# A change to a kernel

A Trainium2 kernel in raw Bass. Each change is traced through the code before it is run; then its result is given, and at the end why.

## The inputs

From the reference program:

~~~python
D_MODEL = 1024
BATCH = 1
SEQ = 1024
DEPTH = 1
MEM_LEN = 256
RW_HEADS = 8
RW_HEAD_DIM = 64
RW_WIDTH = RW_HEADS * RW_HEAD_DIM
DECAY_LORA = 64
AAA_LORA = 64
GATE_LORA = 128
RW_COLS = 3 * RW_WIDTH + DECAY_LORA + AAA_LORA + GATE_LORA
GN_EPS = 64e-5
ML_HEADS = 4
ML_HEAD_DIM = 128
ML_WIDTH = ML_HEADS * ML_HEAD_DIM
ML_CONV = 4
ML_CHUNK = 64
ML_COLS = 4 * ML_WIDTH + 2 * ML_HEADS
ML_NORM_EPS = 1e-6
IN_COLS = RW_COLS + ML_COLS + 2 * D_MODEL
D_FF = 2816
FFN_HALF = 0.5
XA_HEADS = 4
XA_HEAD_DIM = D_MODEL // XA_HEADS
NORM_EPS = 1e-5
kernel_name = "hybrid_rwkv7_mlstm_macaron_memxattn"
~~~

The reference program's inputs, by name, type and shape:

~~~text
x: float32 [1, 1024, 1024]
mem: float32 [1, 256, 1024]
ffn1_norm: float32 [1, 1024]
ffn1_w_gate: float32 [1, 1024, 2816]
ffn1_w_up: float32 [1, 1024, 2816]
ffn1_w_down: float32 [1, 2816, 1024]
mix_norm: float32 [1, 1024]
w_in: float32 [1, 1024, 5896]
rw_mu: float32 [1, 1792]
rw_w0: float32 [1, 512]
rw_w2: float32 [1, 64, 512]
rw_a0: float32 [1, 512]
rw_a2: float32 [1, 64, 512]
rw_g2: float32 [1, 128, 512]
rw_k_k: float32 [1, 512]
rw_k_a: float32 [1, 512]
rw_r_k: float32 [1, 8, 64]
rw_gn_w: float32 [1, 512]
rw_gn_b: float32 [1, 512]
ml_conv_w: float32 [1, 4, 1024]
ml_conv_b: float32 [1, 1024]
ml_i_b: float32 [1, 4]
ml_f_b: float32 [1, 4]
ml_norm: float32 [1, 512]
w_up_rw: float32 [1, 512, 1024]
w_up_ml: float32 [1, 512, 1024]
w_out: float32 [1, 1024, 1024]
xa_norm: float32 [1, 1024]
mem_norm: float32 [1, 1024]
xa_wq: float32 [1, 1024, 1024]
xa_wkv: float32 [1, 1024, 2048]
xa_wo: float32 [1, 1024, 1024]
ffn2_norm: float32 [1, 1024]
ffn2_w_gate: float32 [1, 1024, 2816]
ffn2_w_up: float32 [1, 1024, 2816]
ffn2_w_down: float32 [1, 2816, 1024]
final_norm: float32 [1024]
~~~

## The kernel

This version passes the check below. Parts that the changes do not touch are left out, as marked.

~~~python
from contextlib import ExitStack, nullcontext
import numpy as np
import concourse.bass as bass
from concourse import mybir
P = 128
D = 1024
T = 1024
KD = D // P
HALF = 512
NHALF = T // HALF
MEM = 256
FF = 2816
FFC = FF // P
FF_PARTS = (8, 8, 6)
SEG = 128
NSEG = T // SEG
NH = 8
HD = 64
# ... lines 19 to 59 left out
        self.sem, self.names, self.n = sem, names, len(names)
# ... lines 61 to 90 left out
def layer_kernel(nc, a, out):
    ctx = ExitStack()
    sems = {}
    def sem(name):
        if name not in sems:
            sems[name] = ctx.enter_context(nc.semaphore(name))
        return sems[name]
# ... lines 98 to 109 left out
    top = {}
    def place(group, after, name, shape, dt=F32):
        at = top.get(group, top[after] if after else base)
        size = int(np.prod(shape[1:])) * 4
        top[group] = at + (size + 63) // 64 * 64
        assert top[group] <= end, (group, name, top[group] - end)
        return nc.alloc_sbuf_tensor_at(name, shape, dt, offset=at)
# ... lines 117 to 122 left out
    raw = place("common", "small", "raw", [P, 2, KD * P])
    whi = place("common", "small", "whi", [P, 2, KD * P], F32R)
    wlo = place("common", "small", "wlo", [P, 2, KD * P], F32R)
# ... lines 126 to 137 left out
        at = top[first] + byte
        assert at + int(np.prod(shape[1:])) * 4 <= edge
        return nc.alloc_sbuf_tensor_at(name, shape, dt, offset=at)
    ROW = 4 * T
    nt_a, nms_a = inside("x", 6 * ROW, "nt_a", [P, T]), inside("x", 7 * ROW, "nms_a", [P, T])
    nrm = nc.alloc_sbuf_tensor_at("nrm", [P, T], F32, offset=top["x"] + 9 * ROW)
    dead = base + 4 * C_LOW
    nt_b = nc.alloc_sbuf_tensor_at("nt_b", [P, T], F32, offset=dead)
    nms_b = nc.alloc_sbuf_tensor_at("nms_b", [P, T], F32, offset=dead + ROW)
    assert dead + 2 * ROW <= base + 4 * NCONST
# ... lines 148 to 165 left out
    levels_at = top["mix"]
    Wr = mix("Wr", (P, NH, SEG), F32R)
    Qr = nc.alloc_sbuf_tensor_at("Qr", [P, NH, SEG], F32R, offset=levels_at)
    cum = nc.alloc_sbuf_tensor_at("cum", [P, RC, DEC], F32, offset=levels_at)
    masked_at = top["mix"]
    AL = mix("AL", (P, 2, NH, SEG), F32R)
    ksq, ssc, rinv, nw = (nc.alloc_sbuf_tensor_at(n, [P, RC, SEG], F32, offset=masked_at + k * 4 * RC * SEG)
# ... lines 173 to 180 left out
    gtoks = nc.alloc_sbuf_tensor_at("gtoks", [P, NSEG * MH], F32, offset=(base + 4 * C_SEL + 31) // 32 * 32)
# ... lines 182 to 184 left out
    CN = mix("CN", (P, 2, MH, SEG))
    ifr, brow, nrow, mrow, arow, erow, grow = (
        nc.alloc_sbuf_tensor_at(n, [MH, T], F32, offset=top["x"] + k * ROW)
        for k, n in enumerate(("ifr", "brow", "nrow", "mrow", "arow", "erow", "grow")))
    assert top["proj"] <= top["x"]
    top["fill"] = top["mix"]
    hq = place("fill", None, "hq", [P, HROWS, HALF], F32R)
    assert top["fill"] >= top["x"] + 10 * ROW
    gw = place("fill", None, "gw", [P, 2, 2, KD * P], F32R)
    ev = place("fill", None, "ev", [P, 2, HALF])
    graw = nc.alloc_sbuf_tensor_at("graw", [P, 2, KD * P], F32, offset=top["x"] + 7 * ROW)
    assert top["fill"] <= edge, top["fill"] - edge
# ... lines 197 to 201 left out
    h_at = top["common"] - 2 * KD * ROW
    def in_h(byte, name, shape, dt=F32):
        assert byte + int(np.prod(shape[1:])) * 4 <= 2 * KD * ROW
        return nc.alloc_sbuf_tensor_at(name, shape, dt, offset=h_at + byte)
    KB = 1024
    qT = in_h(0, "qT", [P, KD, T])
    kTx = in_h(32 * KB, "kTx", [P, KD, MEM])
    vx = in_h(40 * KB, "vx", [P, 2, D])
    memhi = in_h(48 * KB, "memhi", [P, KD, MEM], F32R)
    memlo = in_h(56 * KB, "memlo", [P, KD, MEM], F32R)
    qs = in_h(48 * KB, "qs", [P, KD, SEG])
# ... lines 213 to 218 stand in the diff
    memr = nc.alloc_sbuf_tensor_at("memr", [P, 3, MEM], F32, offset=dead + 4 * KB)
    G = [nc.alloc_psum_tensor(f"G{n}", [P, NHALF, HALF], F32) for n in range(4)]
    def flat(ap):
        return ap.rearrange("p a b -> p (a b)")
    def con(col, n=P, rows=P):
        return cst[0:rows, col:col + n]
# ... lines 225 to 229 left out
    credit = 64
    consts_in = sem("consts_in")
    x_in = sem("x_in")
    xc_in = [sem(f"xc_in{n}") for n in range(KD)]
    vec_in = sem("vec_in")
    nr_made = sem("nr_made")
    f_silu = sem("f_silu")
    f_scaled = sem("f_scaled")
    xr_in = sem("xr_in")
# ... lines 239 to 244 stand in the diff
    act_free = sem("act_free")
    dve_free = sem("dve_free")
    phase_end = sem("phase_end")
    dve_seq = sem("dve_seq")
    act_seq = sem("act_seq")
# ... lines 250 to 303 left out
    for f in (1, 2):
        if f == 2:
            stream += [(["rw_in"], PLAIN, 8, 0), (["rw_in"], RW_UNITS - PLAIN, 8, PLAIN), (["ml_in"], 2 * MH, 8, 0),
                       (["if_in"], 1, 8, 0), (["ml_in"], MH, 8, 2 * MH), (["ml_in"], MH, 8, 3 * MH), (["up"], KD, 8, 0), (["w_out"], KD, 8, 0), (["wq"], KD, 8, 0),
                       (["wkv"], 2 * KD, 8, 0), (["wo"], KD, 8, 0)]
        first = 0
        for part, c_ in enumerate(FF_PARTS):
            stream.append(([f"wg{f}", f"wu{f}"], c_, 8, first))
            stream.append(([f"wd{f}_{part}"], KD, c_, 0))
# ... lines 313 to 322 left out
    class Count:
# ... lines 324 to 326 left out
        def advance(self, unit=0, act=0, dve=0, a=0, z=0, norm=0, norms=0):
            self.unit += unit
            self.act += act
            self.dve += dve
            self.a += a
            self.z += z
            self.norm += norm
            self.norms += norms
# ... lines 335 to 340 left out
    def pipelined(eng, iteration, ahead=None):
# ... lines 342 to 347 left out
        else:
            iteration(0, True, False)
            with eng.Fori(1, NSEG) as i:
                iteration(i, True, True)
        iteration(NSEG, False, True)
    def bank_act(n):
        return G[n % 2]
# ... lines 355 to 357 left out
    def _(sp):
        def segment(ap, i):
            return ap.rearrange("u p t -> p u t")[:, :, bass.ds(i * SEG, SEG)]
        def decays(i):
            for n, dst in enumerate((argb, Eb, nmb)):
                src = rows_d[n][:, bass.ds(i * SEG, SEG)].partition_broadcast(P)
                sp.dma_start(dst[:], src).then_inc(bc_in, 16)
        def gate_weights(f):
            k = f % 2
            sp.dma_start(gw[:, k].rearrange("p s c -> p (s c)").bitcast(F32), gw_d[f % GATES]).then_inc(gw_in[k], 16)
        def tokens(h):
            sp.dma_start(hq[:].rearrange("p n t -> p (n t)").bitcast(F32), h_d[h]).then_inc(hq_in, 16)
        def segment_io(i):
            more = i < NSEG - 1
            for r in range(PER_SEG):
                f = i * PER_SEG + r
                sp.wait_ge(fill_made, f + 1)
                if f + 2 < GATES * NHALF:
                    gate_weights(f + 2)
                sp.wait_ge(ev_made, f + 2)
# ... lines 378 to 380 left out
                sp.dma_start(gates_u[f % GATES][:, h * HALF:(h + 1) * HALF], ev[:, r % 2]).then_inc(ev_out[r % 2], 16)
                if r == 0 and more:
                    sp.wait_ge(*f_dve.at("Mu", i))
                    sp.dma_start(zs[:], segment(zrw_d, i + 1)).then_inc(zs_in, 16)
                    sp.wait_ge(*m_dve.at("qe", i))
                    sp.dma_start(zm[:, 0:3 * MH], segment(zml_d[0:3 * MH], i + 1)).then_inc(zm_in, 16)
            sp.wait_ge(*m_pool.at("y3", i))
            sp.dma_start(segment(y_d[RC:KD], i), myo[:]).then_inc(ym_out, 16)
            if more:
                decays(i + 1)
                sp.dma_start(zm[:, 3 * MH:], segment(zml_d[3 * MH:], i + 1)).then_inc(zo_in, 16)
            if i * PER_SEG + PER_SEG == GATES:
                sp.wait_ge(hq_in, 2 * 16)
                sp.sem_inc(hq_ok, NSEG // 2)
        def mixers_io():
            sp.wait_ge(phase_end, 3 * MIX_FREE)
            sp.dma_start(zs[:], segment(zrw_d, 0)).then_inc(zs_in, 16)
            sp.wait_ge(rows_out, 3 * 16)
            decays(0)
            sp.dma_start(zm[:, 0:3 * MH], segment(zml_d[0:3 * MH], 0)).then_inc(zm_in, 16)
            sp.wait_ge(h_out, (2 * NHALF + 1) * 16)
            tokens(0)
            for k in range(2):
                sp.wait_ge(gw_out[k], (GATES // 2 + 1) * 16)
                gate_weights(k)
            sp.dma_start(zm[:, 3 * MH:], segment(zml_d[3 * MH:], 0)).then_inc(zo_in, 16)
            sp.wait_ge(hq_in, 16)
            sp.sem_inc(hq_ok, NSEG // 2)
            for i in range(NSEG):
                segment_io(i)
            sp.wait_ge(phase_end, 3 * MIX_DONE)
        for k in range(2):
            sp.sem_inc(gw_out[k], 16)
            sp.sem_inc(ev_out[k], 16)
        for names, n, tiles, first, u0 in runs():
            w, m = tiles * P, len(names)
            def load(k, name, idx, u):
                sp.wait_ge(split_made, u + (credit - 1))
                sp.dma_start(raw[:, k, 0:w], a[name][idx]).then_inc(raw_in[k], 16)
            def store_split(k, g):
                sp.wait_ge(gate_split, g * 2 + 6)
# ... lines 422 to 427 stand in the diff
                for r in range(rounds):
                    for j, name in enumerate(names):
                        o = r * m + j
                        load((u0 + o) % 2, name, i * rounds + (r + first), i * (rounds * m) + (u0 + o))
                    if stage is not None:
                        g = i * rounds + (r + stage)
                        if peeled and r == 0:
                            sp.wait_ge(nrm_made, 1)
                        sp.wait_ge(gate_split, g * 2 + 2)
                        sp.dma_start(graw[:, r], a["gates_in"][g]).then_inc(graw_in[r], 16)
                        if not (peeled and r == 0):
                            store_split(1 - r, g - 1)
            if stage == 0:
                body(0, True)
                with sp.Fori(1, n // rounds) as i:
                    body(i, False)
            else:
                with loop(sp, n // rounds) as i:
# ... lines 446 to 449 left out
    def _(pool):
        pool.sem_inc(split_made, credit)
        pool.sem_inc(hi_made, credit)
# ... lines 453 to 455 left out
        tt = nc.gpsimd.tensor_tensor
        def copies(col):
            return con(col).unsqueeze(1).to_broadcast([P, NH, P])
        def ahead(i):
# ... lines 460 to 462 left out
            tt(ksq[:], kk[:], kk[:], ALU.mult).then_inc(*l_pool.sig("sq"))
        def iteration(i, front, back, more=True):
# ... lines 465 to 491 left out
            pool.wait_ge(*m_act.at("D", i))
# ... lines 493 to 495 left out
            tt(Tr[:], copies(C_ID), AL[:, 0].bitcast(F32), ALU.subtract).then_inc(*F.sig("T0"))
# ... lines 497 to 511 left out
            tt(Uf[:], copies(C_ID), Ur[:].bitcast(F32), ALU.subtract).then_inc(*F.sig("IU"))
            if more:
                ahead(i + 1)
            pool.wait_ge(*m_dve.at("y1", i))
            tt(hm[:], hm[:], vbc("ml_norm", SEG), ALU.mult).then_inc(*M.sig("y2"))
            pool.wait_ge(*M.at("y2", i))
            pool.wait_ge(ym_out, i * 16 + 16)
            pool.wait_ge(zo_in, i * 16 + 16)
# ... lines 520 to 527 stand in the diff
                nc.gpsimd.tensor_tensor(whi[:, k, 0:w], raw[:, k, 0:w], zero[:].to_broadcast([P, w]),
                                        ALU.add).then_inc(hi_made, 1)
                pool.wait_ge(hi_made, u + (credit + 1))
                nc.gpsimd.tensor_tensor(wlo[:, k, 0:w], raw[:, k, 0:w], whi[:, k, 0:w].bitcast(F32),
                                        ALU.subtract).then_inc(split_made, 1)
            def gate_split_unit(k, g, turn):
# ... lines 534 to 537 left out
                tt(gw[:, k, 1], graw[:, k], gw[:, k, 0].bitcast(F32), ALU.subtract).then_inc(gate_split, 1)
            if names == ["up"]:
                pool.wait_ge(phase_end, 3 * MIX_READY)
                pipelined(pool, iteration, ahead)
            stage = staged.get((names[0], first))
            rounds = 2 if total > 1 else 1
# ... lines 544 to 550 stand in the diff
    def _(pe):
        c = Count()
        pe.sem_inc(unit_used, credit)
        for s in PE_STEPS:
            pe.sem_inc(s.sem, s.n)
        def tile3(dst, k, t, hi, lo, start, stop):
            wh, wl = whi[:, k, t * P:(t + 1) * P], wlo[:, k, t * P:(t + 1) * P]
            nc.tensor.matmul(dst, wh, hi, start=start, stop=False)
            nc.tensor.matmul(dst, wh, lo, start=False, stop=False)
            return nc.tensor.matmul(dst, wl, hi, start=False, stop=stop)
        def product(bank, k, tiles, hi, lo, chunk_ready=None):
            if chunk_ready:
                for n, t in enumerate(tiles):
                    chunk_ready(t)
                    for h in range(NHALF):
                        cols = slice(h * HALF, (h + 1) * HALF)
                        last = tile3(bank[:, h, :], k, t, hi[:, n, cols], lo[:, n, cols], n == 0, n == len(tiles) - 1)
                return last
            for h in range(NHALF):
                cols = slice(h * HALF, (h + 1) * HALF)
                for n, t in enumerate(tiles):
                    last = tile3(bank[:, h, :], k, t, hi[:, n, cols], lo[:, n, cols], n == 0, n == len(tiles) - 1)
            return last
        def unit_ready(u):
            pe.wait_ge(split_made, u + (credit + 1))
        def act_bank(n):
            pe.wait_ge(act_free, n + (credit - 1))
        def dve_bank(n):
            pe.wait_ge(dve_free, n + (credit - 1))
        def pairs(n, first, body):
            if first:
                body(0, True)
                with pe.Fori(1, n // 2) as i:
# ... lines 584 to 587 left out
        def gemm(n, by, tiles=8, hi=hhi, lo=hlo, chunk_ready=None, after_first=None):
            count = c.act if by == "act" else c.dve
            def body(i, first):
                for r in range(min(n, 2)):
                    (act_bank if by == "act" else dve_bank)(i * 2 + (count + r))
                    unit_ready(i * 2 + (c.unit + r))
                    bank = (bank_act if by == "act" else bank_dve)(count + r)
                    product(bank, (c.unit + r) % 2, range(tiles), hi, lo,
                            chunk_ready if first and r == 0 else None).then_inc(unit_used, 1)
# ... lines 597 to 599 left out
            c.advance(unit=n, act=n if by == "act" else 0, dve=n if by == "dve" else 0)
        def norm(acc, width):
            c.sq += 4
            c.norms += 1
            pe.wait_ge(*nsq_dve.at("add1", c.sq - 1))
            pe.wait_ge(consts_in, CONSTS * 16)
            dve_bank(c.dve)
            cols = min(width, HALF)
            for h in range(width // cols):
                last = nc.tensor.matmul(bank_dve(c.dve)[:, h, 0:cols], con(C_ONES), acc[:, h * cols:(h + 1) * cols],
# ... lines 610 to 614 left out
        def ffn(nt):
            for part, n in enumerate(FF_PARTS):
                def body(i, first):
                    for r in range(2):
                        act_bank(i * 2 + (c.act + r))
                        unit_ready(i * 4 + (c.unit + 2 * r))
                        product(bank_act(c.act + r), (c.unit + 2 * r) % 2, range(KD), hhi, hlo,
                                norm_chunk if first and r == 0 else None).then_inc(unit_used, 1)
# ... lines 623 to 627 left out
                        product(bank_dve(c.dve + r), (c.unit + 2 * r + 1) % 2, range(KD), hhi,
                                hlo).then_inc(unit_used, 1)
# ... lines 630 to 643 left out
        def iteration(i, front, back, more=True):
# ... lines 645 to 680 left out
            if front:
                gates(3)
                pe.wait_ge(*f_act.at("Zc", i - 1))
                pe.wait_ge(*l_pool.at("sq", i))
# ... lines 685 to 765 left out
            for n in range(1, LEVELS):
# ... lines 767 to 786 left out
                if n == 3:
                    pe.wait_ge(*m_act.at("aden", i))
                    for h in range(MH):
                        dst = m0[:, h * SEG:(h + 1) * SEG]
                        nc.tensor.matmul(dst, mvtok[:, h, :], Pb[:, h, :], start=True, stop=False)
                        last = nc.tensor.matmul(dst, CN[:, 0, h, :], qe[:, h, :], start=False, stop=True)
# ... lines 793 to 820 left out
            for n, e, r, rows in heads:
                last = nc.tensor.matmul(g2[rows, 1, r * P:(r + 1) * P], atok[:, r, rows], Uf[:, n, :],
                                        start=True, stop=True)
            last.then_inc(*F.sig("Wst"))
            for n, e, r, rows in heads:
                last = nc.tensor.matmul(g0[:, 0, n * HD:(n + 1) * HD], Bm[:, n, :], vtok[:, r, rows],
# ... lines 827 to 839 left out
        def merge():
            def output_chunk(t):
                pe.wait_ge(*sp_dve.at(f"l{t % 2}", t // 2))
            def body(i, first):
                for r in range(2):
                    for n in range(2):
                        if r == 0:
                            dve_bank(i * 2 + (c.dve + n))
                        else:
                            act_bank(i * 2 + (c.act + n))
                        if n == 0:
                            unit_ready(i * 2 + (c.unit + r))
                        bank = bank_dve(c.dve + n) if r == 0 else bank_act(c.act + n)
                        last = product(bank, (c.unit + r) % 2, range(n * RC, (n + 1) * RC),
                                       yhi[:, n * RC:(n + 1) * RC, :], ylo[:, n * RC:(n + 1) * RC, :],
                                       output_chunk if first and r == 0 else None)
                    last.then_inc(unit_used, 1)
# ... lines 857 to 882 stand in the diff
            if back:
                pe.wait_ge(*xp_dve.at("p", j))
                for h in range(XH):
                    for m in range(2):
                        last = nc.tensor.transpose(flat(g1[:])[:, (2 * h + m) * P:(2 * h + m + 1) * P],
                                                   px[:, h, m * P:(m + 1) * P], con(C_ID))
                last.then_inc(*xo_pe.sig("T"))
            if front:
                pe.wait_ge(*xp_act.at("e", i - 1))
                pe.wait_ge(*xp_act.at("q", i))
                for h in range(XH):
                    for n in range(2):
                        last = nc.tensor.matmul(flat(g0[:])[:, h * MEM:(h + 1) * MEM], qs[:, 2 * h + n, :],
                                                kTx[:, 2 * h + n, :], start=n == 0, stop=n == 1)
                last.then_inc(*xp_pe.sig("S"))
            if back:
                pe.wait_ge(*xo_act.at("pt", j))
                pe.wait_ge(*xo_dve.at("lo", j - 1))
                for n in range(KD):
                    for m in range(2):
                        last = nc.tensor.matmul(flat(g2[:])[:, n * P:(n + 1) * P], vx[:, m, n * P:(n + 1) * P],
                                                pxt[:, n // 2, m, :], start=m == 0, stop=m == 1)
                last.then_inc(*xo_pe.sig("O"))
        ffn(nt_a[:])
# ... lines 907 to 911 left out
        act_bank(c.act)
        pe.wait_ge(rows_made, 1)
        for n in range(NSEG):
            last = nc.tensor.matmul(bank_act(c.act)[:, 0, n * MH:(n + 1) * MH], grow[:, n * SEG:(n + 1) * SEG],
# ... lines 916 to 928 left out
        norm(memr[:, 2, :], MEM)
# ... lines 930 to 936 left out
        ffn(nt_b[:])
        norm(nt_b[:], T)
    @block.scalar
    def _(act):
        c = Count()
        act.sem_inc(act_free, credit)
# ... lines 943 to 947 left out
        def park_tokens():
            act.wait_ge(*nh_dve.at("l1", c.norm - 1))
            for q in range(NHALF):
                for n, src in enumerate((hhi, hlo)):
                    dst = h_d[q][:, n * KD * HALF:(n + 1) * KD * HALF].rearrange("p (k t) -> p k t", k=KD)
                    act.dma_start(dst, src[:, :, q * HALF:(q + 1) * HALF].bitcast(F32)).then_inc(h_out, 16)
# ... lines 954 to 958 left out
        def output_ready(u):
            act.wait_ge(unit_used, u + (credit + 1))
        def split_chunks(gain, hi, ready, park=False):
            for k in range(KD):
# ... lines 963 to 966 left out
                if gain:
                    activation(hi[:, k, :], x_, ACT.Copy, scale=v1(gain, k)).then_inc(*nh_act.sig(f"c{k % 2}"))
                act.wait_ge(*nsq_dve.at(f"add{k % 2}", c.sq + k // 2 - 1))
                activation(nsq[:, k % 2, :], x_, ACT.Square).then_inc(*nsq_act.sig(f"sq{k % 2}"))
            c.sq += 4
            c.norm += 4 if gain else 0
        def residual(gain, hi, park=False):
            def ready(k):
                act.wait_ge(dve_free, c.dve + k + 1 + credit)
# ... lines 976 to 985 left out
        def mem_norm():
            for k in range(KD):
                act.wait_ge(*nsq_dve.at(f"add{k % 2}", c.sq + k // 2 - 1))
                activation(memq[:, k % 2, :], memx[:, k, :], ACT.Square).then_inc(*nsq_act.sig(f"sq{k % 2}"))
            c.sq += 4
            norm_root(memr[:, 0, :], memr[:, 1, :])
            for k in range(KD):
                act.wait_ge(*mh_dve.at(f"h{k % 2}", k // 2))
                activation(memhi[:, k, :], memh[:, k % 2, :], ACT.Copy).then_inc(*mh_act.sig(f"c{k % 2}"))
        def ffn(gain, hi, nms, park=False):
            norm_root(nms, nrx[:])
            for n in FF_PARTS:
                with loop(act, n // 2) as i:
                    for r in range(2):
                        act.wait_ge(act_free, i * 2 + (c.act + r + 1 + credit))
                        activation(s0[:], s0[:], ACT.Silu).then_inc(f_silu, 1)
                        act.wait_ge(dve_free, i * 2 + (c.dve + r + 1 + credit))
                        activation(ahi[:, i * 2 + r, :], s1[:], ACT.Copy).then_inc(a_hi, 1)
# ... lines 1004 to 1007 left out
        def store_z(dst, r, turn):
            act.dma_start(dst, po[:, r, :]).then_inc(z_out[r], 16)
# ... lines 1010 to 1017 left out
        def project_ml():
# ... lines 1019 to 1027 left out
            act.wait_ge(act_free, c.act + credit)
            act.dma_start(ifr[:], ifs[0:MH, :]).then_inc(x_in, 16)
            act.dma_start(grow[:], ifs[MH:2 * MH, :]).then_inc(x_in, 16)
            for i in range(MH // 2):
                for r in range(2):
                    act.wait_ge(act_free, i * 2 + (c.act + r + 1 + credit))
# ... lines 1034 to 1037 left out
            with act.Fori(0, MH // 2) as i:
                for r in range(2):
                    act.wait_ge(act_free, i * 2 + (c.act + r + 1 + credit))
# ... lines 1041 to 1048 left out
            activation(gtoks[:], bank_act(c.act)[:, 0, 0:NSEG * MH], ACT.Copy).then_inc(gtoks_made, 1)
            act.sem_inc(act_free, 1)
# ... lines 1051 to 1056 left out
        def store_output(j):
            act.wait_ge(*b_pool.at("y4", j))
            act.dma_start(y_d[0:RC].rearrange("r p t -> p r t")[:, :, bass.ds(j * SEG, SEG)], yo[:]).then_inc(yr_out, 16)
        def ahead_gate(i):
            activation(gsig[:], zs[:, 13, :], ACT.Tanh, scale=0.5).then_inc(*l_act.sig("gt"))
        def ahead(i, gate=True):
            act.wait_ge(zs_in, i * 16 + 16)
            activation(lora[0:HD, :], zs[0:HD, 12, :], ACT.Tanh).then_inc(*l_act.sig("th"))
            activation(lora[HD:P, :], zs[HD:P, 12, :], ACT.Copy).then_inc(*l_act.sig("ad"))
# ... lines 1066 to 1076 left out
        def iteration(i, front, back, more=True):
# ... lines 1078 to 1080 left out
            if front:
                log_exp_tables()
                activation(gtok[:], gtoks[:, bass.ds(i * MH, MH)], ACT.Copy).then_inc(*M.sig("gtok"))
# ... lines 1084 to 1091 left out
            if back:
# ... lines 1093 to 1097 left out
                for e in range(2):
                    rows = slice(e * HD, (e + 1) * HD)
                    activation(flat(Ys[rows]), g2[rows, e, :], ACT.Copy).then_inc(*B.sig(f"Y{e}"))
            if front:
                act.wait_ge(*m_pe.at("kT", i))
                activation(flat(mktok[:]), m0, ACT.Copy).then_inc(*M.sig("ktok"))
# ... lines 1104 to 1106 left out
                for name, dst, src in (("a", atok, g0[:, 0, :]), ("v", vtok, g1[:, 1, :]), ("b", btok, g0[:, 1, :]),
# ... lines 1108 to 1111 left out
                    activation(flat(dst[:]), src, ACT.Copy).then_inc(*F.sig(f"{name}tok"))
                act.wait_ge(*m_pe.at("vT", i))
                activation(flat(mvtok[:]), m0, ACT.Copy).then_inc(*M.sig("vtok"))
# ... lines 1115 to 1118 left out
                last.then_inc(*M.sig("D"))
# ... lines 1120 to 1127 left out
            for n in range(1, LEVELS):
                act.wait_ge(*f_pe.at(f"W{n}", i))
                activation(flat(Wr[:]), flat(g1[:]), ACT.Copy).then_inc(*F.sig(f"Wc{n}"))
                if n > 1:
                    act.wait_ge(*f_pe.at(f"V{n - 1}", i))
                    activation(flat(Tr[:]), flat(g2[:]), ACT.Copy).then_inc(*F.sig(f"Tc{n - 1}"))
# ... lines 1134 to 1143 left out
            activation(flat(Tr[:]), flat(g2[:]), ACT.Copy).then_inc(*F.sig(f"Tc{LEVELS - 1}"))
# ... lines 1145 to 1147 left out
            activation(flat(W1m[:]), g2[:, 1, :], ACT.Copy).then_inc(*F.sig("W1c"))
            act.wait_ge(*f_pe.at("Z", i))
            activation(flat(Zm[:]), g0[:, 0, :], ACT.Copy).then_inc(*F.sig("Zc"))
# ... lines 1151 to 1153 left out
            activation(flat(gout[:]), g2[:, 0, :], ACT.Copy).then_inc(*F.sig("gev"))
# ... lines 1155 to 1164 left out
        def split_load(src, hi):
            with act.Fori(0, KD // 2) as i:
                for r in range(2):
                    act.wait_ge(*sp_dve.at(f"l{r}", i + (c.split - 1)))
                    act.dma_start(ysg[:, r, :], src[i * 2 + r]).then_inc(sp_in[r], 16)
                for r in range(2):
                    act.wait_ge(sp_in[r], (i + (c.split + 1)) * 16)
                    activation(hi[:, i * 2 + r, :], ysg[:, r, :], ACT.Copy).then_inc(*sp_act.sig(f"c{r}"))
            c.split += 4
        def merge():
# ... lines 1175 to 1181 left out
            def chunks(i, more):
                for r in range(2):
                    act.wait_ge(sg_in[r], i * 32 + 32)
                    activation(sg[:, r], sg[:, r], ACT.Sigmoid).then_inc(*mg_act.sig(f"s{r}"))
                    act.wait_ge(*mg_dve.at(f"mo{r}", i))
                    activation(hhi[:, i * 2 + r, :], mo[:, r, :], ACT.Copy).then_inc(*mg_act.sig(f"h{r}"))
                    if more:
                        load_gates(i + 1, r)
            with act.Fori(0, KD // 2 - 1) as i:
# ... lines 1191 to 1208 stand in the diff
            if front:
                act.wait_ge(*xp_pe.at("S", i - 1))
                activation(qs[:], qT[:, :, bass.ds(i * SEG, SEG)], ACT.Copy).then_inc(*xp_act.sig("q"))
            if back:
                act.wait_ge(*xo_pe.at("T", j))
                activation(pxt[:].rearrange("p h m t -> p (h m t)"), flat(g1[:]), ACT.Copy).then_inc(*xo_act.sig("pt"))
            if front:
                act.wait_ge(*xp_dve.at("nmx", i))
                for h in range(XH):
                    last = activation(sx[:, h, :], flat(g0[:])[:, h * MEM:(h + 1) * MEM], ACT.Exp, scale=XA_SCALE,
                                      bias=mx[:, XH + h:XH + h + 1], accum_out=mx[:, 2 * XH + h:2 * XH + h + 1])
                last.then_inc(*xp_act.sig("e"))
            if back:
                act.wait_ge(*xo_pe.at("O", j))
                activation(ahi[:, :, bass.ds(j * SEG, SEG)], flat(g2[:]).rearrange("p (k t) -> p k t", k=KD),
                           ACT.Copy).then_inc(*xo_act.sig("hi"))
# ... lines 1225 to 1227 left out
        for dst, src in const_loads:
            act.dma_start(dst, src).then_inc(consts_in, 16)
# ... lines 1230 to 1233 left out
        ffn("mix_norm", hhi, nms_a[:], park=True)
# ... lines 1235 to 1249 left out
        act.wait_ge(unit_used, c.unit + credit)
        for k in range(KD):
            act.dma_start(xT[:, k, :], x_park[:, k, :]).then_inc(xc_in[k], 16)
        residual("xa_norm", ahi)
        norm_root(nms_b[:], nrx[:])
        act.wait_ge(nr_made, 1)
        act.dma_start(memx[:], a["mem"]).then_inc(x_in, 16)
# ... lines 1257 to 1262 stand in the diff
        pipelined(act, attend)
        barrier(act, c)
        residual("ffn2_norm", hhi)
        ffn(None, None, nms_b[:])
        norm_root(nms_b[:], nrx[:])
        for k in range(KD):
# ... lines 1269 to 1272 left out
    def _(dve):
        c = Count()
        dve.sem_inc(dve_free, credit)
# ... lines 1276 to 1279 left out
        tt, ts, stt = nc.vector.tensor_tensor, nc.vector.tensor_scalar, nc.vector.scalar_tensor_tensor
# ... lines 1281 to 1284 left out
        def output_ready(u):
            dve.wait_ge(unit_used, u + (credit + 1))
        def add_squares(k, sq, t):
            n, it = k % 2, c.sq + k // 2
            dve.wait_ge(*nsq_act.at(f"sq{n}", it))
            dve.wait_ge(*(nsq_dve.at("add0", it) if n else nsq_dve.at("add1", it - 1)))
            tt(t, t, sq[:, n, :], ALU.add).then_inc(*nsq_dve.sig(f"add{n}"))
        def split_chunk(k, gain, hi, lo, t):
            if gain:
                dve.wait_ge(*nh_act.at(f"c{k % 2}", c.norm + k // 2))
                stt(lo[:, k, :], xT[:, k, :], v1(gain, k), hi[:, k, :].bitcast(F32), ALU.mult,
                    ALU.subtract).then_inc(*nh_dve.sig(f"l{k % 2}"))
            add_squares(k, nsq, t)
        def split_chunks(gain, hi, lo, t, ready):
# ... lines 1299 to 1302 left out
            c.sq += 4
            c.norm += 4 if gain else 0
        def residual(scale, gain, hi, lo, t, loaded=None):
            def ready(k):
                output_ready(c.unit + k)
# ... lines 1308 to 1311 left out
                dve.wait_ge(dve_free, c.dve + k + 1 + credit)
            split_chunks(gain, hi, lo, t, ready)
            c.advance(unit=KD, dve=KD)
        def partial(scale):
            with loop(dve, KD // 2) as i:
                for r in range(2):
                    output_ready(i * 2 + (c.unit + r))
                    x_ = xT[:, i * 2 + r, :]
                    stt(x_, flat(bank_dve(c.dve + r)[:]), scale, x_, ALU.mult, ALU.add).then_inc(dve_free, 1)
            c.advance(unit=KD, dve=KD)
        def norm_root(width, ms, r, t):
            dve.wait_ge(norm_sum, c.norms + 1)
            src_ps = bank_dve(c.dve)
            src_ps = flat(src_ps[:]) if width == T else src_ps[:, 0, 0:width]
            ts(ms, src_ps, 1.0 / D, EPS, ALU.mult, ALU.add).then_inc(norm_ms, 1)
            dve.wait_ge(norm_r, c.norms + 1)
            step(stt(t, r, -0.5, r, ALU.mult, ALU.mult))
            step(tt(t, t, ms, ALU.mult))
# ... lines 1330 to 1340 stand in the diff
                dve.wait_ge(*mh_dve.at(f"l{n}", k // 2 - 1))
                stt(memh[:, n, :], memx[:, k, :], v1("mem_norm", k), r, ALU.mult, ALU.mult).then_inc(*mh_dve.sig(f"h{n}"))
                if n:
                    for m in range(2):
                        dve.wait_ge(*mh_act.at(f"c{m}", k // 2))
                        tt(memlo[:, k - 1 + m, :], memh[:, m, :], memhi[:, k - 1 + m, :].bitcast(F32),
                           ALU.subtract).then_inc(*mh_dve.sig(f"l{m}"))
        def ffn(gain, hi, lo, nt, nms):
            norm_root(T, nms, nrx[:], nt)
            for n in FF_PARTS:
                with loop(dve, n // 2) as i:
                    for r in range(2):
                        output_ready(i * 4 + (c.unit + 2 * r))
                        dve.wait_ge(dve_free, i * 2 + (c.dve + r + credit))
                        tt(s0[:], flat(bank_act(c.act + r)[:]), nrx[:], ALU.mult).then_inc(act_free, 1)
                        dve.wait_ge(f_silu, i * 2 + (c.a + r + 1))
                        tt(s0[:], s0[:], nrx[:], ALU.mult).then_inc(f_scaled, 1)
                        output_ready(i * 4 + (c.unit + 2 * r + 1))
# ... lines 1359 to 1362 left out
                        tt(alo[:, i * 2 + r, :], s1[:], ahi[:, i * 2 + r, :].bitcast(F32),
                           ALU.subtract).then_inc(a_lo, 1)
                c.advance(unit=2 * n, act=n, dve=n, a=n)
# ... lines 1366 to 1368 left out
        def evacuate(dst, n):
            return tt(dst, flat(bank_act(n)[:]), nrm[:], ALU.mult)
        def project_rw():
            with dve.Fori(0, RW_UNITS // 2) as i:
                for r in range(2):
                    output_ready(i * 2 + (c.unit + r))
# ... lines 1375 to 1377 left out
                    dve.sem_inc(act_free, 1)
                    tt(pd[:, r, :], stg[:, r, 2:2 + T], stg[:, r, 3:3 + T], ALU.subtract).then_inc(*rp_dve.sig(f"d{r}"))
                    dve.wait_ge(*rp_dve.at(f"d{r}", i))
                    dve.wait_ge(z_out[r], (i + 1) * 16)
                    stt(po[:, r, :], pd[:, r, :], vec[:, bass.ds(i * 2 + (VCOL["rw_mu"] + r), 1)], stg[:, r, 3:3 + T],
                        ALU.mult, ALU.add).then_inc(*rp_dve.sig(f"m{r}"))
            c.advance(unit=RW_UNITS, act=RW_UNITS, z=RW_UNITS // 2)
        def project_ml():
            with dve.Fori(0, MH) as i:
                for r in range(2):
                    output_ready(i * 2 + (c.unit + r))
                    def w(name):
                        return vec[:, bass.ds(i * 2 + (VCOL[name] + r), 1)]
# ... lines 1391 to 1393 left out
                    dve.sem_inc(act_free, 1)
# ... lines 1395 to 1401 left out
            c.advance(unit=2 * MH, act=2 * MH, z=MH)
            output_ready(c.unit)
            evacuate(ifs[:], c.act).then_inc(act_free, 1)
            c.advance(unit=1, act=1)
        def project_values(n):
            with loop(dve, n) as i:
                for r in range(2):
                    output_ready(i * 2 + (c.unit + r))
                    dve.wait_ge(z_out[r], (i + (c.z + 1)) * 16)
                    evacuate(po[:, r, :], c.act + r).then_inc(act_free, 1)
# ... lines 1412 to 1419 left out
        def iteration(i, front, back):
# ... lines 1421 to 1427 left out
            def gram(name, dst, src, mask):
                nc.vector.copy_predicated(dst[:], copies(mask).bitcast(U32), three(flat(src[:]))).then_inc(*F.sig(name))
# ... lines 1430 to 1440 left out
            if front:
# ... lines 1442 to 1449 left out
                tt(dec[:], cum[:], hend[:].to_broadcast([P, RC, DEC]), ALU.subtract).then_inc(*F.sig("cc"))
# ... lines 1451 to 1497 left out
            dve.wait_ge(*m_act.at("D", i))
# ... lines 1499 to 1503 left out
            tt(Ur[:], copies(C_ID), three(flat(g1[:])), ALU.subtract).then_inc(*F.sig("U0"))
# ... lines 1505 to 1508 left out
            for n in range(1, LEVELS):
# ... lines 1510 to 1521 left out
                tt(flat(Ur[:]), flat(Ur[:]).bitcast(F32), flat(g0[:]), ALU.subtract).then_inc(*F.sig(f"U{n}"))
# ... lines 1523 to 1538 left out
            tt(flat(Qr[:]), flat(Uf[:]), flat(g1[:]), ALU.subtract).then_inc(*F.sig("Q"))
# ... lines 1540 to 1546 left out
            for n, (name, src) in enumerate((("C", g0[:, 1, :]), ("N", m0))):
                dve.wait_ge(*m_pe.at(f"d{name}", i))
                part = CN[:, n].rearrange("p h t -> p (h t)")
                tt(part, part, src, ALU.add).then_inc(*M.sig(name))
        def mlstm_rows():
# ... lines 1552 to 1559 left out
            for n in range(NSEG):
                cols = slice(n * SEG, (n + 1) * SEG)
# ... lines 1562 to 1570 left out
        def split_load(hi, lo):
            with dve.Fori(0, KD // 2) as i:
                for r in range(2):
                    dve.wait_ge(*sp_act.at(f"c{r}", i + c.split))
                    tt(lo[:, i * 2 + r, :], ysg[:, r, :], hi[:, i * 2 + r, :].bitcast(F32),
                       ALU.subtract).then_inc(*sp_dve.sig(f"l{r}"))
            c.split += 4
        def merge():
            S = mg_dve
            with dve.Fori(0, KD // 2) as i:
                for r in range(2):
                    output_ready(i * 2 + (c.unit + r))
                    dve.wait_ge(*mg_act.at(f"s{r}", i))
                    dve.wait_ge(*S.at(f"l{r}", i - 1))
                    banks = [bank_act(c.act + n) if r else bank_dve(c.dve + n) for n in range(2)]
# ... lines 1586 to 1588 left out
                    dve.sem_inc(act_free if r else dve_free, 2)
                    tt(mo[:, r, :], mo[:, r, :], sg[:, r, 1, :], ALU.add).then_inc(*S.sig(f"mo{r}"))
                    dve.wait_ge(*mg_act.at(f"h{r}", i))
                    tt(hlo[:, i * 2 + r, :], mo[:, r, :], hhi[:, i * 2 + r, :].bitcast(F32),
                       ALU.subtract).then_inc(*S.sig(f"l{r}"))
            c.advance(unit=KD, act=KD, dve=KD)
        def attend(i, front, back):
            S, (g0, g1, g2, g3) = xp_dve, G
            j = i - 1
            if front:
# ... lines 1599 to 1607 left out
                tt(px[:], sx[:], mx[:, 3 * XH:4 * XH].unsqueeze(2).to_broadcast([P, XH, MEM]),
                   ALU.mult).then_inc(*S.sig("p"))
            if back:
                dve.wait_ge(*xo_act.at("hi", j))
                cols = bass.ds(j * SEG, SEG)
                tt(alo[:, :, cols], flat(g2[:]).rearrange("p (k t) -> p k t", k=KD), ahi[:, :, cols].bitcast(F32),
                   ALU.subtract).then_inc(*xo_dve.sig("lo"))
# ... lines 1615 to 1621 left out
        ffn("mix_norm", hhi, hlo, nt_a[:], nms_a[:])
# ... lines 1623 to 1645 left out
        step(nc.vector.memset(memr[:, 2, :], 0.0))
        dve.sem_inc(nr_made, 1)
        def queries(first, n):
            for k in range(first, first + n):
                output_ready(c.unit)
                tt(qT[:, k, :], flat(bank_act(c.act)[:]), nrx[:], ALU.mult).then_inc(act_free, 1)
# ... lines 1652 to 1660 stand in the diff
        residual(1.0, "ffn2_norm", hhi, hlo, nt_b[:])
        ffn(None, None, None, nt_b[:], nms_b[:])
        norm_root(T, nms_b[:], nrx[:], nt_b[:])
        assert c.seq == FINAL_SEQ, c.seq
        for k in range(KD):
            x_ = xT[:, k, :]
            stt(x_, x_, v1("final_norm", k), nrx[:], ALU.mult, ALU.mult).then_inc(dve_seq, 1)
    ctx.close()
def constants():
    c = np.zeros((P, NCONST), np.float32)
    p, f = np.arange(P)[:, None], np.arange(P)[None, :]
# ... lines 1672 to 1680 left out
    c[:, C_ADD:C_ADD + P] = np.where(p <= f, 0.0, -1e30)
    c[:, C_RST:C_RST + RC * DEC] = np.arange(RC * DEC) % DEC != 0
    for h in range(MH):
        c[h, C_SEL + h * P:C_SEL + (h + 1) * P] = 1
    c[:, C_RSC] = 10 * np.log(2.0)
    return c
def kernel(**inputs):
    import concourse.bacc as bacc
    from concourse.bass_utils import run_bass_kernel_spmd
    g = {k: np.asarray(v) for k, v in inputs.items()}
    def units(w):
        k, n = w.shape[0] // P, w.shape[1] // P
        return np.ascontiguousarray(w.reshape(k, P, n, P).transpose(2, 1, 0, 3).reshape(n, P, k * P))
    def cols(v):
        return v.reshape(-1, P).T
    arrays = {}
    for f in ("ffn1", "ffn2"):
        n = f[-1]
        arrays[f"wg{n}"] = units(g[f"{f}_w_gate"][0])
        arrays[f"wu{n}"] = units(g[f"{f}_w_up"][0])
        at = 0
        for part, c in enumerate(FF_PARTS):
            arrays[f"wd{n}_{part}"] = units(g[f"{f}_w_down"][0][at * P:(at + c) * P])
# ... lines 1704 to 1706 left out
    arrays["rw_in"] = units(w_in[:, :rw])
    arrays["ml_in"] = units(w_in[:, rw:rw + mlc])
    wif = np.zeros((D, P), np.float32)
    wif[:, :2 * MH] = w_in[:, rw + mlc:rw + mlc + 2 * MH]
    arrays["if_in"] = units(wif)
    gates = rw + mlc + 2 * MH
    arrays["gates_in"] = units(w_in[:, gates:])
# ... lines 1714 to 1720 stand in the diff
    arrays["x"] = np.ascontiguousarray(g["x"][0].T.reshape(KD, P, T).transpose(1, 0, 2))
    arrays["mem"] = np.ascontiguousarray(g["mem"][0].T.reshape(KD, P, MEM).transpose(1, 0, 2))
    vecs = {n: g[n] if n == "final_norm" else g[n][0] for n, _ in VECS if n in g}
    for j in range(4):
        vecs[f"conv_w{j}"] = g["ml_conv_w"][0, j]
    vecs["conv_b"] = g["ml_conv_b"][0]
    arrays["vecs"] = np.ascontiguousarray(np.concatenate([cols(vecs[n].reshape(-1)) for n, _ in VECS], axis=1))
    arrays["gate_b"] = np.ascontiguousarray(np.stack([g["ml_i_b"][0], g["ml_f_b"][0]], axis=1))
    arrays["consts"] = constants()
    nc = bacc.Bacc("TRN2", target_bir_lowering=False, num_devices=1)
    aps = {n: nc.dram_tensor(f"in_{n}", v.shape, F32, kind="ExternalInput").ap() for n, v in arrays.items()}
    out = nc.dram_tensor("out", [KD, P, T], F32, kind="ExternalOutput").ap()
    layer_kernel(nc, aps, out)
    res = run_bass_kernel_spmd(nc, [{f"in_{n}": v for n, v in arrays.items()}], core_ids=[0])
    return res.results[0]["out"].reshape(D, T).T.reshape(1, T, D)
~~~

## The check

Each version is built for the chip and then run in the instruction-level simulator with its race detector on. The run must end, and the outputs must be finite and agree with the reference within bounds. A version can fail by a data race, a semaphore race, a deadlock, NaN or inf, wrong values, a read of memory that it has not written, or a refusal by the build. The simulator fills memory that was never written with NaN and refuses most reads of bytes that still belong to an earlier tile. The race detector takes semaphore waits and drains, with what follows from them, as order. Queue order serves between TensorE's matmuls and transposes, except in the row-tile case below; on another engine it does not order a compute instruction's write after an earlier compute instruction's read, whatever the distance. It also counts as data races, when nothing orders them, two engines on one PSUM bank and 32-partition quadrant, reads included; two matmuls from different row tiles of one tiling mode into one bank and quadrant; and two Pool instructions in which different Q7 cores both read or both write the same 16 partitions, the cores being counted from each operand's start partition. A wait on an engine's compute instruction covers its earlier compute instructions. Most reads of SBUF or PSUM bytes last written under another tensor's name are refused, padding included.

## Change 1, to the kernel above

~~~diff
--- before.py
+++ after.py
@@ -213,6 +213,8 @@
     sx = in_h(52 * KB, "sx", [P, XH, MEM])
     px = in_h(56 * KB, "px", [P, XH, MEM])
     pxt = in_h(60 * KB, "pxt", [P, XH, 2, SEG])
+    rawkv = nc.alloc_sbuf_tensor_at("rawkv", [P, 2 * KD - 2, KD * P], F32, offset=top["x"])
+    assert top["x"] + (2 * KD - 2) * KD * P * 4 <= top["ffn"]
     memx = nc.alloc_sbuf_tensor_at("memx", [P, KD, MEM], F32, offset=edge - 8192)
     memq = nc.alloc_sbuf_tensor_at("memq", [P, 2, MEM], F32, offset=dead)
     memh = nc.alloc_sbuf_tensor_at("memh", [P, 2, MEM], F32, offset=dead + 2 * KB)
@@ -239,6 +241,7 @@
     zero_made = sem("zero_made")
     pool_ready = sem("pool_ready")
     raw_in = [sem("raw_in0"), sem("raw_in1")]
+    kv_in = [sem(f"kv_in{n}") for n in range(2 * KD - 2)]
     hi_made = sem("hi_made")
     split_made = sem("split_made")
     unit_used = sem("unit_used")
@@ -422,6 +425,13 @@
                 sp.dma_start(gw_d[g], gw[:, k].rearrange("p s c -> p (s c)").bitcast(F32)).then_inc(gw_out[k], 16)
             if names == ["up"]:
                 mixers_io()
+            if names == ["wkv"]:
+                for u in range(2):
+                    load((u0 + u) % 2, "wkv", u, u0 + u)
+                sp.wait_ge(unit_used, u0 + credit)
+                for u in range(2, n):
+                    sp.dma_start(rawkv[:, u - 2, :], a["wkv"][u]).then_inc(kv_in[u - 2], 16)
+                continue
             stage = staged.get((names[0], first))
             rounds = 1 if m % 2 == 0 or n == 1 else 2
             def body(i, peeled):
@@ -520,8 +530,12 @@
             tt(myo[:], hm[:], zm[:, 12:16, :], ALU.mult).then_inc(*M.sig("y3"))
         nc.gpsimd.memset(zero[:], 0.0).then_inc(zero_made, 1)
         pool.wait_ge(zero_made, 1)
+        aside = 0
         for names, n, tiles, first, u0 in runs():
             w, total = tiles * P, n * len(names)
+            if names == ["wkv"]:
+                aside = len(kv_in) // 2
+                continue
             def split(k, u, turn):
                 pool.wait_ge(unit_used, u + (credit - 1))
                 pool.wait_ge(raw_in[k], turn * 16)
@@ -544,7 +558,7 @@
             with loop(pool, total // rounds) as i:
                 for r in range(rounds):
                     u = u0 + r
-                    split(u % 2, i * rounds + u, i + (u // 2 + 1))
+                    split(u % 2, i * rounds + u, i + (u // 2 + 1 - aside))
                     if stage is not None:
                         gate_split_unit(r, i * rounds + (r + stage), i + (stage // 2 + 1))
     @block.tensor
@@ -857,26 +871,31 @@
             pairs(KD, True, body)
             c.advance(unit=KD, act=KD, dve=KD)
         def keys_values():
-            for part in range(2):
-                with pe.Fori(0, KD // 2) as i:
-                    for r in range(2):
-                        act_bank(i * 2 + (c.act + r))
-                        unit_ready(i * 2 + (c.unit + r))
-                        k = (c.unit + r) % 2
-                        bank = bank_act(c.act + r)
-                        if part == 0:
-                            for t in range(KD):
-                                last = tile3(bank[:, 0, 0:MEM], k, t, memhi[:, t, :], memlo[:, t, :], t == 0, t == KD - 1)
-                        else:
-                            for m in range(2):
-                                rows, dst = slice(m * P, (m + 1) * P), bank[:, m, 0:P]
-                                for t in range(KD):
-                                    wh, wl = whi[:, k, t * P:(t + 1) * P], wlo[:, k, t * P:(t + 1) * P]
-                                    nc.tensor.matmul(dst, memhi[:, t, rows], wh, start=t == 0, stop=False)
-                                    nc.tensor.matmul(dst, memhi[:, t, rows], wl, start=False, stop=False)
-                                    last = nc.tensor.matmul(dst, memlo[:, t, rows], wh, start=False, stop=t == KD - 1)
+            with pe.Fori(0, KD // 2) as i:
+                for r in range(2):
+                    act_bank(i * 2 + (c.act + r))
+                    unit_ready(i * 2 + (c.unit + r))
+                    for t in range(KD):
+                        last = tile3(bank_act(c.act + r)[:, 0, 0:MEM], (c.unit + r) % 2, t, memhi[:, t, :],
+                                     memlo[:, t, :], t == 0, t == KD - 1)
+                    last.then_inc(unit_used, 1)
+            c.advance(unit=KD, act=KD)
+            with pe.Fori(0, KD // 4) as i:
+                for r in range(2):
+                    act_bank(i * 2 + (c.act + r))
+                    for h in range(2):
+                        unit_ready(i * 4 + (c.unit + 2 * r + h))
+                        k = (c.unit + h) % 2
+                        for m in range(2):
+                            rows, dst = slice(m * P, (m + 1) * P), bank_act(c.act + r)[:, m, 0:2 * P]
+                            for n in range(KD // 2):
+                                t, cols = h * (KD // 2) + n, slice(n * 2 * P, (n + 1) * 2 * P)
+                                nc.tensor.matmul(dst, memhi[:, t, rows], whi[:, k, cols], start=t == 0, stop=False)
+                                nc.tensor.matmul(dst, memhi[:, t, rows], wlo[:, k, cols], start=False, stop=False)
+                                last = nc.tensor.matmul(dst, memlo[:, t, rows], whi[:, k, cols], start=False,
+                                                        stop=t == KD - 1)
                         last.then_inc(unit_used, 1)
-                c.advance(unit=KD, act=KD)
+            c.advance(unit=KD, act=KD // 2)
         def attend(i, front, back):
             g0, g1, g2, g3 = G
             j = i - 1
@@ -1191,18 +1210,30 @@
                 chunks(i, True)
             chunks(KD // 2 - 1, False)
             c.advance(unit=KD, act=KD, dve=KD)
+        def key_weights(u):
+            k, at = (c.unit + u) % 2, c.unit + u
+            if u < 2:
+                act.wait_ge(raw_in[k], (at // 2 + 1) * 16)
+                src = raw[:, k, :]
+            else:
+                act.wait_ge(kv_in[u - 2], 16)
+                src = rawkv[:, u - 2, :]
+            if u == 0:
+                act.wait_ge(split_made, at + credit)
+            act.wait_ge(unit_used, at + (credit - 1))
+            activation(whi[:, k, :], src, ACT.Copy).then_inc(hi_made, 1)
         def keys_values():
-            with act.Fori(0, KD // 2) as i:
-                for r in range(2):
-                    output_ready(i * 2 + (c.unit + r))
-                    activation(kTx[:, i * 2 + r, :], bank_act(c.act + r)[:, 0, 0:MEM], ACT.Copy).then_inc(act_free, 1)
-            c.advance(unit=KD, act=KD)
-            with act.Fori(0, KD // 2) as i:
-                for r in range(2):
-                    output_ready(i * 2 + (c.unit + r))
-                    activation(vx[:, :, bass.ds((i * 2 + r) * P, P)], bank_act(c.act + r)[:, :, 0:P],
+            for u in range(2 * KD):
+                output_ready(c.unit + u)
+                if u + 2 < 2 * KD:
+                    key_weights(u + 2)
+                if u < KD:
+                    activation(kTx[:, u, :], bank_act(c.act + u)[:, 0, 0:MEM], ACT.Copy).then_inc(act_free, 1)
+                elif u % 2:
+                    n = (u - KD) // 2
+                    activation(vx[:, :, n * 2 * P:(n + 1) * 2 * P], bank_act(c.act + KD + n)[:, :, 0:2 * P],
                                ACT.Copy).then_inc(act_free, 1)
-            c.advance(unit=KD, act=KD)
+            c.advance(unit=2 * KD, act=KD + KD // 2)
         def attend(i, front, back):
             g0, g1, g2, g3 = G
             j = i - 1
@@ -1257,6 +1288,8 @@
         act.wait_ge(x_in, 5 * 16)
         mem_norm()
         c.advance(unit=KD, act=KD)
+        for u in range(2):
+            key_weights(u)
         act.wait_ge(act_free, c.act + credit)
         keys_values()
         barrier(act, c)
@@ -1330,11 +1363,12 @@
             step(stt(r, t, 1.5, r, ALU.add, ALU.mult))
             dve.sem_inc(dve_free, 1)
             c.advance(norms=1, dve=1)
+        def mem_squares():
+            for k in range(KD):
+                add_squares(k, memq, memr[:, 2, :])
+            c.sq += 4
         def mem_norm():
             ms, r, t = (memr[:, n, :] for n in range(3))
-            for k in range(KD):
-                add_squares(k, memq, t)
-            c.sq += 4
             norm_root(MEM, ms, r, t)
             for k in range(KD):
                 n = k % 2
@@ -1652,9 +1686,21 @@
                 c.advance(unit=1, act=1)
         queries(0, 2)
         dve.wait_ge(x_in, 5 * 16)
+        mem_squares()
+        queries(2, 2)
         mem_norm()
-        queries(2, KD - 2)
-        c.advance(unit=2 * KD, act=2 * KD)
+        queries(4, 3)
+        def key_weights(u):
+            k, at = (first_kv + u) % 2, first_kv + u
+            dve.wait_ge(hi_made, at + (credit + 1))
+            src = raw[:, k, :] if u < 2 else rawkv[:, u - 2, :]
+            tt(wlo[:, k, :], src, whi[:, k, :].bitcast(F32), ALU.subtract).then_inc(split_made, 1)
+        first_kv = c.unit + 1
+        key_weights(0)
+        queries(7, 1)
+        for u in range(1, 2 * KD):
+            key_weights(u)
+        c.advance(unit=2 * KD, act=KD + KD // 2)
         barrier(dve, c)
         pipelined(dve, attend)
         barrier(dve, c)
@@ -1714,7 +1760,9 @@
     arrays["up"] = units(np.concatenate([g["w_up_rw"][0], g["w_up_ml"][0]], axis=0))
     arrays["w_out"] = units(g["w_out"][0])
     arrays["wq"] = units(g["xa_wq"][0])
-    arrays["wkv"] = units(g["xa_wkv"][0])
+    wkv = g["xa_wkv"][0]
+    values = wkv[:, D:].reshape(2, KD // 2, P, KD // 2, 2 * P).transpose(3, 0, 2, 1, 4).reshape(KD, P, KD * P)
+    arrays["wkv"] = np.ascontiguousarray(np.concatenate([units(wkv[:, :D]), values], axis=0))
     arrays["wo"] = units(g["xa_wo"][0])
     arrays["lora_wa"] = np.concatenate([g["rw_w2"][0], g["rw_a2"][0]], axis=0)
     arrays["lora_g"] = np.ascontiguousarray(g["rw_g2"][0])
~~~

### Trace

**Step 1. Hunks in order.**
- Allocation: `rawkv`, [P, 14, 1024] F32, 56 KiB per partition at `top["x"]`, asserted to end by `top["ffn"]`.
- `kv_in`: 14 new semaphores.
- SP: for `wkv`, two `load` calls into `raw`, then a wait on `unit_used`, then 14 DMAs into `rawkv`, then `continue`.
- Pool: `wkv` is skipped, `aside = 7`; later `raw_in` turns are lowered by 7.
- PE: keys are as before; values use 256 columns, two units per pair of banks, 4 outputs.
- ACT: new `key_weights` writes `whi`, increments `hi_made`; `keys_values` is unrolled.
- ACT: two `key_weights` calls before `keys_values`.
- DVE: `mem_squares` is split from `mem_norm`.
- DVE: query evacuations are reordered; new `key_weights` writes `wlo`, increments `split_made`.
- Host: the value half of `wkv` is packed anew.

**Step 2. Unit numbers.** ffn1 gives 24+24+20 = 68. The projections add 14 (1792/128), 8, 1, 4 and 4; `up`, `w_out` and `wq` add 24. Thus `wkv` starts at u0 = 123 and covers 123 to 138; `wo` starts at 139. With credit 64, a counter that has finished units 0 to u stands at 65+u.

**Step 3. Space and `rawkv` bytes.** 14 × 4096 = 57344 bytes, bounded by the assert. SP issues the writes after `unit_used >= 187`, so every `wq` matmul reading `ahi`/`alo` has completed. Whether anything else live, such as `nrx`, lies in those 56 KiB depends on placements left out. The reads use the name `rawkv`, after `kv_in[u-2] >= 16` on ACT and through `hi_made` on DVE. `attend` rewrites `ahi`/`alo` only after the barriers.

**Step 4. Do the `raw_in` turns add up?** ACT at 123 uses k = 1 and waits (61+1)·16; odd loads before it are 1 to 121, which is 61, so its own is the 62nd. At 124 the turn is 63; even loads 0 to 122 are 62. For `wo`, unit 139 has 139//2+1−7 = 63 and unit 140 has 64. Both agree with the actual load counts.

**Step 5. Handover from Pool to ACT and DVE.** Can the new increments mingle with Pool's for 122? ACT runs `if u == 0: act.wait_ge(split_made, at + credit)`, which is 187, so Pool has finished unit 122. `hi_made` is then 187 and ACT makes it 188. DVE waits `at + (credit+1)` = 188, then raises `split_made` to 188. That boundary is explicitly ordered. It also covers Pool's reads of `whi`.

**Step 6. Can the start deadlock?** ACT's unit 123 needs `unit_used >= 186`, meaning query 6 has been multiplied. Query 7 needs the bank of query 5, which `queries(4, 3)` releases first. DVE then waits for `hi_made` 188, while PE is free to finish query 7. ACT's unit 124 needs 187, which query 7 supplies. PE needs `split_made` 188 for unit 123, and DVE's `key_weights(0)` gives it. On the memory norm, `mem_squares` precedes `queries(2, 2)`, so PE may take the norm before or after queries 2 and 3: two ACT banks are free after `queries(0, 2)`. No cycle is seen.

**Step 7. Middle trip.** With u = 6, ACT waits for unit 129 and calls `key_weights(8)` (at = 131), which needs `unit_used >= 194`, already met since units 0 to 129 are done. It writes `whi[1]`, last read by unit 129. DVE's `wlo[1]` write follows through `hi_made`. PE waits for `split_made` 196. Inside the run, one ACT and one DVE keep the order.

**Step 8. Value arithmetic.** The host transpose gives unit 2n+h, with contraction chunks h·4 to h·4+3, each 256 columns wide. PE uses t = h·4+n and columns n·256, which match. Each m has its own bank; `start` is at t = 0 and `stop` at t = 7. A 256-column fp32 output fits half a bank. ACT copies pair n after u = 9, 11, 13 and 15 into `vx` columns n·256, from bank `c.act + KD + n`. PE's `act=KD // 2` agrees with ACT and DVE. The `activation` from F32 to the F32R `whi` and DVE's SBUF subtraction use engines that may access SBUF.

**Step 9. Handover back from ACT and DVE to Pool.** Does anything correspond to the wait of Step 5? Pool takes `continue` on `wkv` and enters `wo`. Before its `hi_made` increment, its `split` for unit 139 has only:
- `pool.wait_ge(unit_used, u + (credit - 1))`, value 202, i.e. unit 137 is used;
- `pool.wait_ge(raw_in[k], turn * 16)`, turn 63.

SP's load for 139 waits for `split_made >= 202`, meaning the split of 137 is finished. Neither names unit 138.

ACT produces hi(138) with `key_weights(15)` in iteration u = 13, after `unit_used >= 201`. PE's unit 137 needs `split_made >= 202` and `act_bank` for pair 3, which is released by pair 1's copy at u = 11. Neither depends on hi(138). Once unit 136 completes, PE can run 137 while ACT runs the 138 copy, with no order between them.

**Step 10. Consequences by value.** `hi_made` stands at 202 after hi(137). The next increment may be ACT's for 138 or Pool's for 139, and either takes it to 203. DVE's `key_weights(15)` waits for 203, so different increments can meet that wait. If Pool's comes first, DVE may read `whi[0]` before ACT has written it.

A second instance is `split_made`. Pool waits for `hi_made >= 204`, after which its wlo(139) increment is unordered with DVE's wlo(138) increment. PE waits for 203 before unit 138, and SP waits for 203 before load 140; either increment satisfies both. The old code had Pool make both units in one stream, with its wait on `hi_made` between them.

**Step 11. Could a barrier close it?** ACT and DVE call `barrier` after `keys_values`, but the printed Pool loop for `wo` has no `phase_end` wait, nor do SP's printed lines from load to load. Pool therefore runs ahead during the last value units. Buffer parity protects the data (139 uses slot 1, 138 slot 0), but not the shared counters. The Trainium skill's "Architecture — The Big Picture" states that engines run in parallel and synchronize only through semaphores, so timing alone gives no order.

**Step 12. Weighing.** Arithmetic, turns and the first handover hold. The return of `hi_made` and `split_made` to Pool at unit 139 lacks an order with unit 138. In likely timing the values would still be right, but a race detector should see two unordered incrementers able to meet one wait. The hidden placement under `rawkv` is a lesser uncertainty. The forecast is a semaphore race.

Verdict before the run: it fails with a semaphore race (chance of passing: 7 in 100).

### Result

The version failed with a semaphore race.

~~~text
SemaphoreRace: Pool (I-1793) increments semaphore 133:hi_made from 203 to 204 and is not ordered after DVE (I-11250)'s wait for it >= 203, which can be met by Activation (I-9567) (incremented it to 203) and also by this update: on hardware the wait may pass after either.
~~~

## Trying a fix

Steps 9 and 10 found this: Pool's 203-to-204 increment of hi_made is unit 139's, Activation's 202-to-203 is unit 138's, and DVE waits for 203 in key_weights(15). Pool needs split_made >= 203 before wo; that one wait also closes the split_made instance.

~~~diff
--- before.py
+++ after.py
@@ -536,4 +536,5 @@
             if names == ["wkv"]:
                 aside = len(kv_in) // 2
+                pool.wait_ge(split_made, u0 + n + credit)
                 continue
             def split(k, u, turn):
~~~

With u0 = 123, n = 16 and credit 64 the wait is for 203, which only DVE's wlo(138) increment reaches. That increment follows ACT's hi(138) and DVE's wait, so Pool's increments for 139 come after all three. Nothing that makes unit 138 needs Pool, so no cycle appears. No space or count changes. The remaining risk is a later fault, in attend or after it, that the stop hid, or a wrong value. Chance of passing: 88 in 100.

The patched version passed the check.

The run confirms that the single wait ends the race on `hi_made`, with no later fault in `attend` or beyond; the patched version was not run on a chip. It cures the fault and keeps the whole change. It gives up Pool's start on unit 139 while unit 138 is still being made. SP could hold `load` of unit 139 for the same count instead, which would delay that load as well.

## Why change 1 failed

The deciding rule, from the message and the settled way in which waits count: an increment that could meet a wait in place of the intended one must be ordered after that wait, or after the increments that the wait counts. Before the change Pool alone made the increments of both counters for these units, in one stream. A chip could be harmed: engines synchronize only through semaphores, so with Pool first DVE may read `whi` slot 0 before ACT writes it (not run).

The trace in hindsight. Step 9 decided it, by looking at the return to Pool that mirrors the handover closed in step 5; step 10 named the pair of increments and the wait. Recounted: u0 = 123, turns 62, 63, 63, 64, and the thresholds 202, 203 and 204 all hold. One phrase is false: step 11's "Buffer parity protects the data". The slots do differ, but a wait passed on the wrong increment lets DVE read `whi[0]` early, as step 10 itself says. The `split_made` fault of step 10 is real by the code, and the patched version removes it. Step 3's doubt about what lies under `rawkv` rested on left-out placements; the patched version's pass settles it for the simulator.

To carry over. When a run of units moves to other engines but keeps shared counting semaphores, check both the first and the last handover. On each counter, the returning engine's increments must be ordered after the others' last increments or after the waits that those are to meet, directly or through another engine. The slot rule that reaches two units back does not give that order.
